# A change to a kernel

A Trainium2 kernel in raw Bass. Each change is traced through the code before it is run; then its result is given, and at the end why.

## The inputs

From the reference program:

~~~python
D_MODEL = 1024
BATCH = 1
SEQ = 256
DEPTH = 2
GRID_W = 64
CTX_LEN = 256
F_GROUPS = 4
F_DIM = 64
F_WIDTH = F_GROUPS * F_DIM
A_HEADS = 4
A_DH = 64
A_DV = 2 * A_DH
A_QK_WIDTH = A_HEADS * 2 * A_DH
A_WIDTH = A_HEADS * A_DV
Q_BLOCK = 128
ROPE_BASE = 10000.0
G_GROUPS = 4
G_DIM = 64
G_WIDTH = G_GROUPS * G_DIM
CHUNK = 128
MIX_WIDTH = F_WIDTH + A_WIDTH + G_WIDTH
IN_COLS = F_WIDTH + 2 * A_QK_WIDTH + A_WIDTH + 2 * G_WIDTH
COL_SPLITS = [F_WIDTH, F_WIDTH + A_QK_WIDTH, F_WIDTH + 2 * A_QK_WIDTH, F_WIDTH + 2 * A_QK_WIDTH + A_WIDTH]
N_EXPERTS = 16
N_EXPERT_GROUPS = 4
EXPERTS_PER_GROUP = N_EXPERTS // N_EXPERT_GROUPS
TOP_K = 2
D_EXPERT = 512
LN_EPS = 1e-5
RMS_EPS = 1e-5
DEEPNORM_ALPHA = (2 * DEPTH) ** 0.25
DEEPNORM_BETA = (8 * DEPTH) ** -0.25
kernel_name = "hybrid_fourier_diffattn_sgu_moe_dit"
_drawn_inputs = setup_inputs
def setup_inputs(seed: int = 0) -> dict:
    key = jax.random.key(seed)
    ks = jax.random.split(key, 22)
    D = D_MODEL
    f32 = jnp.float32
    def nrm(k, shape, scale):
        return jax.random.normal(k, shape, f32) * scale
    return {
        "x": nrm(ks[0], (BATCH, SEQ, D), 1.0),
        "c": nrm(ks[1], (BATCH, D), 1.0),
        "ctx": nrm(ks[2], (BATCH, CTX_LEN, D), 1.0),
        "c_ctx": nrm(ks[3], (D,), 1.0),
        "w_ada": nrm(ks[4], (DEPTH, D, 6 * D), 0.5 * D ** -0.5),
        "b_ada": nrm(ks[5], (DEPTH, 6 * D), 0.02),
        "w_in": nrm(ks[6], (DEPTH, D, IN_COLS), D ** -0.5),
        "w_fourier": nrm(ks[7], (DEPTH, F_GROUPS, F_DIM, F_DIM), F_DIM ** -0.5),
        "diff_lambda": nrm(ks[8], (DEPTH, 4, A_DH), 0.1),
        "diff_subln": 1.0 + nrm(ks[9], (DEPTH, A_DV), 0.02),
        "sgu_ln_g": 1.0 + nrm(ks[10], (DEPTH, G_WIDTH), 0.02),
        "sgu_ln_b": nrm(ks[11], (DEPTH, G_WIDTH), 0.02),
        "sgu_w": nrm(ks[12], (DEPTH, G_GROUPS, CHUNK, CHUNK), CHUNK ** -0.5),
        "sgu_b": 1.0 + nrm(ks[13], (DEPTH, G_GROUPS, CHUNK), 0.02),
        "w_out": nrm(ks[14], (DEPTH, MIX_WIDTH, D), DEEPNORM_BETA * MIX_WIDTH ** -0.5),
        "ln_g": 1.0 + nrm(ks[15], (DEPTH, 2, D), 0.02),
        "ln_b": nrm(ks[16], (DEPTH, 2, D), 0.02),
        "w_router": nrm(ks[17], (D, N_EXPERTS), D ** -0.5),
        "router_bias": nrm(ks[18], (N_EXPERTS,), 0.01),
        "moe_w1": nrm(ks[19], (DEPTH, N_EXPERTS, D, D_EXPERT), D ** -0.5),
        "moe_w3": nrm(ks[20], (DEPTH, N_EXPERTS, D, D_EXPERT), D ** -0.5),
        "moe_w2": nrm(ks[21], (DEPTH, N_EXPERTS, D_EXPERT, D), DEEPNORM_BETA * D_EXPERT ** -0.5),
    }
def setup_inputs(seed=0):
    import zlib
    import numpy as np
    out = dict(_drawn_inputs(seed))
    spreads = {}
    factors = {'b_ada': 2.833,
     'diff_lambda': 8.0,
     'diff_subln': 25.701,
     'sgu_ln_g': 44.147,
     'sgu_ln_b': 36.405,
     'sgu_b': 38.259}
    for name, (base, spread) in spreads.items():
        noise = np.random.default_rng([zlib.crc32(name.encode()), seed]).standard_normal(out[name].shape)
        drawn = base * np.exp(spread * noise) if base else spread * noise
        out[name] = jnp.asarray(drawn.astype(out[name].dtype))
    for name, factor in factors.items():
        out[name] = (out[name] * factor).astype(out[name].dtype)
    return out
~~~

## The kernel

This version passes the check below. Parts that the changes do not touch are left out, as marked.

~~~python
import math
from contextlib import ExitStack
import numpy as np
import concourse.bass as bass
from concourse import mybir
F32 = mybir.dt.float32
I32 = mybir.dt.int32
ALU = mybir.AluOpType
ACT = mybir.ActivationFunctionType
AXX = mybir.AxisListType.X
P = 128
D = 1024
KD = D // P
DEPTH = 2
SEQ = 256
GRID_W = 64
HEADS = 4
DH = 64
NEXP = 16
# ... lines 20 to 22 left out
SLOTS = 6
SCALE = DH ** -0.5
BIG = 1e30
ROWS = 32
# ... lines 27 to 31 left out
CHUNKS = [("q", 256, 512, tiles), ("k", 768, 512, lambda L: 4), ("g", 1792, 512, tiles),
# ... lines 33 to 37 left out
COUNTS = {
# ... lines 39 to 43 left out
    "ln1_norm": tiles, "ln2_norm": tiles, "affine": lambda L: 1,
    "h1_cols": lambda L: 2, "hx_cols": lambda L: 2,
    "mask_ready": lambda L: 1,
    "dest_ready": lambda L: 1, "mixed_ready": tiles,
# ... lines 48 to 64 stand in the diff
    T = tiles(L)
    def ada(cs, L=L):
        out = []
        for n, c in enumerate(cs):
            out.append(("ada", L, c))
# ... lines 70 to 80 stand in the diff
    jobs += [("fT", L, t) for t in range(T)]
    jobs += [("v", L, t) for t in range(4)]
    jobs += [("fU", L, t) for t in range(T)]
    jobs += [("fY", L, s, pr) for s in range(T // 2) for pr in range(2)]
    jobs += [("sg", L, t) for t in range(T)]
    U = len(units(L))
    jobs += [("even",)]
    jobs += [("s", L, u, c) for u in range(2) for c in range(2)]
    for u in range(U):
        if u + 2 < U:
            jobs += [("s", L, u + 2, 0), ("s", L, u + 2, 1)]
# ... lines 92 to 102 left out
    jobs += [("rt", L, T - 1)]
    jobs += [("hx", L, t, hf) for t in range(T) for hf in range(2)]
    jobs += [("rk", L), ("ct", L)]
    jobs += [("moe", L)]
    return jobs
def make_plan():
    fills = [0] * 8
    bank, moe_base = {}, {}
    n = 0
    for L in range(DEPTH):
        for key in plan_layer(L):
# ... lines 114 to 119 stand in the diff
            if key[0] == "moe":
                moe_base[L] = list(fills)
                continue
            b = n % 8
# ... lines 124 to 127 left out
def ring_plan():
# ... lines 129 to 131 left out
    def put(key):
        nonlocal pos
        s = pos % SLOTS
        pos += 1
        fill[s] += 1
# ... lines 137 to 143 stand in the diff
        for c in range(4, 10):
            put(("ada", L, c))
        put(("out", L, 0)), put(("out", L, 1))
        put(("ada", L, 10)), put(("ada", L, 11))
        pos = -(-pos // SLOTS) * SLOTS
        base[L] = list(fill)
# ... lines 150 to 153 left out
def constants():
# ... lines 155 to 164 left out
    col = np.tile(np.arange(GRID_W, dtype=np.float32), SEQ // GRID_W)
# ... lines 166 to 169 left out
    two = lambda w: w.reshape(2, P, -1).transpose(1, 0, 2).reshape(P, -1)
    sel = np.zeros((P, 2))
# ... lines 172 to 180 left out
    at, cols, o = {}, [], 0
    for k, v in parts.items():
        at[k] = (o, o + v.shape[1])
# ... lines 184 to 186 left out
def backbone(nc, x, c, ctx, c_ctx, w_ada, b_ada, w_in, w_fourier, diff_lambda, diff_subln, sgu_ln_g, sgu_ln_b,
             sgu_w, sgu_b, w_out, ln_g, ln_b, w_router, router_bias, moe_w1, moe_w3, moe_w2, const, out):
    CAT = constants()[1]
    BANK, MOE_BASE = make_plan()
# ... lines 191 to 194 left out
    with es:
        def sb(name, shape):
            return es.enter_context(nc.sbuf_tensor(name, shape, F32))
        def sem(name):
            return es.enter_context(nc.semaphore(name))
        X = sb("X", [P, 4, D])
        H = sb("H", [P, 4 * D])
        XT = sb("XT", [P, KD, 512])
        RA = sb("RA", [P, 2048])
        RB = sb("RB", [P, 2048])
# ... lines 205 to 207 left out
        AT = sb("AT", [P, 2, 512])
        W = sb("W", [P, SLOTS, 4096])
        R4 = sb("R4", [P, 2, 512])
        CT = sb("CT", [P, KD, 32])
        CR = sb("CR", [P, 2, KD])
# ... lines 213 to 219 stand in the diff
        SHC = sb("SHC", [P, 2, KD, 2])
        WF = sb("WF", [P, 2, P])
        AB = sb("AB", [P, 2, 2, P])
        SWT = sb("SWT", [P, 4, P])
# ... lines 224 to 227 left out
        WR = sb("WR", [P, KD, NEXP])
        RBIAS = sb("RBIAS", [P, NEXP])
# ... lines 230 to 245 left out
        GATE = sb("GATE", [P, 4, NEXP])
# ... lines 247 to 262 left out
        PS = es.enter_context(nc.psum_tensor("PS", [P, 8, 512], F32))
        def cst(name):
            a, b = CAT[name]
            return C[:, a:b]
        IDENT = cst("ident")
# ... lines 268 to 270 left out
        QR = RA[:, :].rearrange("p (t d) -> p t d", t=4)
        VR = QR
        KR = RB[:, :].rearrange("p (t d) -> p t d", t=4)
        FT = RB[:, 0:1024].rearrange("p (t a c) -> p t a c", t=4, a=2)
        OB = KR
        GR = RC[:, :].rearrange("p (t d) -> p t d", t=4)
# ... lines 277 to 279 left out
        U = EX[:, :, :].rearrange("p t (a b c) -> p t a b c", a=2, b=2)
# ... lines 281 to 285 left out
        XGT = XT[:, 0, 0:8 * ROWS].rearrange("p (k s) -> p k s", k=4)
        ATX = AT[:, 0, 0:4 * ROWS].rearrange("p (k s) -> p k s", k=2)
        UP_PS, TURN_PS, ROWS_PS, DOWN_PS = PS[:, 0, :], PS[:, 2, :], PS[:, 4, :], PS[:, 6, :]
        G2 = H[:, :].rearrange("p (b k d) -> p b k d", b=2, k=2)
        SWR = EX[:, 3, :].rearrange("p (g q) -> p g q", g=4)
        bank_full = [sem(f"bank_full{b}") for b in range(8)]
        bank_free = [sem(f"bank_free{b}") for b in range(8)]
        w_full = [sem(f"w_full{s}") for s in range(SLOTS)]
        S = {name: sem(name) for name in COUNTS}
        x_in = sem("x_in")
        const_in = sem("const_in")
# ... lines 297 to 303 stand in the diff
        wf_zero = sem("wf_zero")
        ln_in = sem("ln_in")
        lamgain_ready = sem("lamgain_ready")
        setup_ready = sem("setup_ready")
        cexp_ready = sem("cexp_ready")
        cT_ready = sem("cT_ready")
        dve_step = sem("dve_step")
        act_step = sem("act_step")
        pool_step = sem("pool_step")
        out_written = sem("out_written")
        lam_exp = sem("lam_exp")
        lam_sum = sem("lam_sum")
        xg_filled = sem("xg_filled")
        y_filled = sem("y_filled")
        xg_scattered = sem("xg_scattered")
        g_in = [sem(f"g_in{b}") for b in range(2)]
        meta_ready = sem("meta_ready")
        weighed = sem("weighed")
        halves_ready = sem("halves_ready")
        per_layer = lambda name: [sem(f"{name}{L}") for L in range(DEPTH)]
# ... lines 324 to 337 left out
        def full(eng, key):
            b, n = BANK[key]
            eng.wait_ge(bank_full[b], n)
            return PS[:, b, :]
        def freed(key):
            return bank_free[BANK[key][0]]
        passed = sem("passed")
# ... lines 345 to 358 left out
        def read(eng, key):
            b, n = BANK[key]
            eng.wait_ge(bank_free[b], n)
        w_src = {}
        for L in range(DEPTH):
# ... lines 364 to 369 left out
        def slot(key):
            s = PLACE[key][0]
            cw = w_src[key][1]
            return W[:, s, 0:KD * cw].rearrange("p (k n) -> p k n", k=KD)
# ... lines 374 to 384 left out
        def req(L, kind, t):
            order = ["sgu", "att", "ln1", "ln2"]
            return sum(4 * tiles(l) for l in range(L)) + order.index(kind) * tiles(L) + t
        block = es.enter_context(nc.Block())
        @block.sync
        def _(sp):
            def moe_load(L, e, n, at):
                s = 3 * e + n
                k = 4 if n < 2 else 2
                dst = W[:, s, :].rearrange("p (q x) -> p q x", q=2)
                src = (moe_w1, moe_w3, moe_w2)[n][L, at, :, :]
# ... lines 396 to 409 stand in the diff
                if key[0] == "moe":
                    L = key[1]
                    T = tiles(L)
                    mb = MOE_BASE[L]
                    for s in sorted(range(SLOTS), key=lambda s: order.index(last[s])):
                        full(sp, last[s])
                        moe_load(L, s // 3, s % 3, s // 3)
                    sp.wait_ge(meta_ready, L + 1)
                    with sp.Fori(1, PAIRS) as i:
                        for e in range(2):
                            through = steps_before(sp, L, 2 * i + (e - 1))
                            sp.wait_ge(up_done[L], through)
                            for n in range(2):
                                moe_load(L, e, n, bass.ds(2 * i + e, 1))
                            sp.wait_ge(down_done[L], through)
                            moe_load(L, e, 2, bass.ds(2 * i + e, 1))
                    last = [("moe", L)] * SLOTS
                    continue
                s, n = PLACE[key]
                if last[s] and last[s][0] == "moe":
                    L0 = last[s][1]
                    done = up_done[L0] if s % 3 < 2 else down_done[L0]
                    sp.wait_ge(done, steps_of_layer(sp, L0) if s >= 3 else steps_before(sp, L0, NEXP - 1))
                elif last[s]:
                    full(sp, last[s])
# ... lines 435 to 444 stand in the diff
            pool.memset(HALF[:, :], -0.5).then_inc(pool_step, 1)
            pool.wait_ge(pool_step, 1)
            def params(L):
                if L:
                    pool.wait_ge(S["on_ready"], val("on_ready", L - 1, tiles(L - 1) - 1))
                    pool.wait_ge(S["sgu_ready"], val("sgu_ready", L - 1, tiles(L - 1) - 1))
                pool.dma_start(LM[:, :, :].rearrange("p a d -> p (a d)"),
                               diff_lambda[L].rearrange("a d -> (a d)").partition_broadcast(P)).then_inc(layer_small_in, 16)
                pool.dma_start(GAIN[:, :], diff_subln[L].partition_broadcast(P)).then_inc(layer_small_in, 16)
                pool.dma_start(SG[:, 0, :], sgu_ln_g[L].partition_broadcast(P)).then_inc(layer_small_in, 16)
                pool.dma_start(SG[:, 1, :], sgu_ln_b[L].partition_broadcast(P)).then_inc(layer_small_in, 16)
# ... lines 456 to 462 left out
            def load_ln(L, j):
                if j:
                    pool.wait_ge(S["affine"], val("affine", L, 0))
                pool.dma_start(LNR[:, 0, :], ln_g[L, j].partition_broadcast(P)).then_inc(ln_in, 16)
                pool.dma_start(LNR[:, 1, :], ln_b[L, j].partition_broadcast(P)).then_inc(ln_in, 16)
# ... lines 468 to 477 left out
            def experts(L):
# ... lines 479 to 484 left out
                pool.wait_ge(S["dest_ready"], val("dest_ready", L, 0))
# ... lines 486 to 493 left out
                def load_rows(n, b):
                    for q in range(2):
                        pool.dma_start(XRAW[b][ROWS * q:ROWS * q + ROWS, :], part_of_rows(xg_rows, n, slice(512 * q, 512 * q + 512)))                            .then_inc(rows_in[b][L], 16)
                def store_rows(n, b):
                    for q in range(4):
                        pool.dma_start(part_of_rows(y_rows, n, slice(256 * q, 256 * q + 256)), YO[b][ROWS * q:ROWS * q + ROWS, :])                            .then_inc(y_written[b][L], 16)
# ... lines 500 to 528 left out
                for b, half in enumerate(steps_by_half(pool, L)):
# ... lines 530 to 532 left out
                for t in range(T):
                    if t >= 2:
                        rstd(req(L, "ln2", t - 2), 1)
                        pool.wait_ge(S["mixed_ready"], val("mixed_ready", L, t - 2))
                    for k in range(2):
                        pool.indirect_dma_start(out=G2[:, t % 2, k, :], out_offset=None, in_=y_rows[0:BLOCKS * ROWS, :],
                                                in_offset=bass.IndirectOffsetOnAxis(ap=DEST[:, t, k:k + 1], axis=0))\
# ... lines 540 to 545 stand in the diff
            for L in range(DEPTH):
                if L == 0:
                    pool.wait_ge(x_in, 32)
                    pool.dma_start(xg_rows[0:BLOCKS * ROWS, :].rearrange("(n p) d -> p n d", p=P),
                                   X[:, 0, :].unsqueeze(1).to_broadcast([P, BLOCKS * ROWS // P, D])).then_inc(xg_filled, 16)
                    pool.dma_start(y_rows[NEXP * ROWS:BLOCKS * ROWS, :].rearrange("(n p) d -> p n d", p=P),
                                   X[:, 0, :].unsqueeze(1).to_broadcast([P, (BLOCKS - NEXP) * ROWS // P, D])).then_inc(y_filled, 16)
                rstds(L, "sgu")
                rstds(L, "att")
                full(pool, ("s", L, len(units(L)) - 1, 1))
                load_ln(L, 0)
                rstds(L, "ln1")
                experts(L)
                if L + 1 < DEPTH:
# ... lines 560 to 580 stand in the diff
                        key = ("mod", L, c_, r)
                        ps = full(act, key)
                        if c_ == 10 and r == 0:
                            act.wait_ge(S["ln1_norm"], val("ln1_norm", L, tiles(L) - 1))
                        copy(GT[:, r, 512 * (c_ % 2):512 * (c_ % 2) + 512], ps, freed(key))
            def modulated(key, kind, t):
                ps = full(act, key)
                hf = key[3]
                for k in range(4):
                    n = 4 * hf + k
                    ins = nc.scalar.activation(XT[:, n, P * t:P * t + P], ps[:, P * k:P * k + P], ACT.Identity,
                                               bias=MB[:, kind, n, t // 2:t // 2 + 1], scale=MA[:, kind, n, t // 2:t // 2 + 1])
                ins.then_inc(freed(key), 1)
            def lambdas(L):
                act.wait_ge(lam_sum, L + 1)
                nc.scalar.activation(LAM[:, 2:4], LAM[:, 0:2], ACT.Exp).then_inc(lam_exp, 1)
            def weigh(L, t):
                g_wait(act, L, t)
                g0 = G2[:, t % 2, 0, :]
                nc.scalar.activation(g0, g0, ACT.Copy, scale=WK2[:, t, 0:1]).then_inc(weighed, 1)
# ... lines 601 to 610 stand in the diff
                            act.wait_ge(S["h1_cols"], val("h1_cols", L, hf))
                            modulated(job + (hf,), 0, t)
                        if L and t + 2 < 4:
                            weigh(L - 1, t + 2)
                    elif job[0] in ("q", "k"):
                        copy((QR if job[0] == "q" else KR)[:, job[2], :], full(act, job), freed(job))
                if L == 0:
                    lambdas(0)
                for t in range(T):
                    key = ("g", L, t)
                    ps = full(act, key)
                    nc.scalar.activation(GR[:, t, :], ps, ACT.Gelu_apprx_tanh)\
                        .then_inc(freed(key), 1)
# ... lines 624 to 626 left out
                for t in range(T):
                    key = ("qT", L, t)
                    ps = full(act, key).rearrange("p (h t) -> p h t", h=HEADS)
                    nc.scalar.activation(QT[:, :, P * t:P * t + P], ps, ACT.Copy, scale=SCALE).then_inc(freed(key), 1)
# ... lines 631 to 641 left out
                def exps(u):
                    t, h = UN[u]
                    nk = 512 if t < 2 else 256
                    act.wait_ge(S["bias_ready"], val("bias_ready", L, u))
                    if u >= 2:
                        full(act, ("aT", L, u - 2))
                    for cc in range(2):
                        key = ("s", L, u, cc)
                        ps = full(act, key)
                        ins = nc.scalar.activation(EX[:, 2 * (u % 2) + cc, 0:nk], ps[:, 0:nk], ACT.Exp,
                                                   bias=NB[:, u % 2, cc:cc + 1],
                                                   accum_out=SM[:, u % 2, cc:cc + 1]).then_inc(freed(key), 1)
# ... lines 654 to 735 left out
            for t in range(2):
                act.wait_ge(S["ln2_norm"], val("ln2_norm", DEPTH - 1, t))
                act.dma_start(out[0, P * t:P * t + P, :], X[:, t, :]).then_inc(out_written, 16)
            act.wait_ge(out_written, 32)
        @block.vector
        def _(dve):
            steps = [0]
            def link(ins):
                steps[0] += 1
                ins.then_inc(dve_step, 1)
                dve.wait_ge(dve_step, steps[0])
# ... lines 747 to 753 stand in the diff
            dve.tensor_tensor(CT[:, :, 0:2].rearrange("p k s -> p s k"), CE[:, :, :], CR[:, :, :], ALU.mult).then_inc(cT_ready, 1)
            def lam(L):
                dve.wait_ge(layer_small_in, 16 * LAYER_DMAS * (L + 1))
                for j in range(2):
# ... lines 758 to 763 left out
                link(dve.tensor_tensor(LAM[:, 4:5], LAM[:, 2:3], LAM[:, 3:4], ALU.subtract))
                link(dve.tensor_scalar(LAM[:, 6:7], LAM[:, 4:5], -1.0, -LAM_INIT[L], ALU.mult, ALU.add))
                link(dve.tensor_scalar(GAIN[:, :], GAIN[:, :], 1.0 - LAM_INIT[L], None, ALU.mult))
            JUNK2 = JUNK[:, 0:DH]
# ... lines 768 to 776 stand in the diff
                ks = slice(4 * hf, 4 * hf + 4)
                ps = full(dve, key)[:, 0:8].rearrange("p (k s) -> p k s", s=2)
                plain = L == 0 and kind == 0
                if c_ % 6 < 2:
                    if L and hf == 0:
                        read(dve, ("hT", L - 1, 3, 1) if kind == 0 else ("xT", L - 1, tiles(L - 1) - 1, 1))
                    dve.tensor_copy((MB if plain else SHC)[:, kind, ks, :], ps).then_inc(freed(key), 1)
                    return
                name = ("h1_cols", "hx_cols")[kind]
                if plain:
                    dve.tensor_scalar(MA[:, kind, ks, :], ps, 1.0, None, ALU.add).then_inc(freed(key), 1)
                    read(dve, ("col", L, c_ - 2))
                    read(dve, key)
                    dve.sem_inc(S[name], 1)
                    return
                gain, offset = (LNC[:, n, L if kind else L - 1, 1 - kind, ks].unsqueeze(2).to_broadcast([P, 4, 2]) for n in range(2))
                link(dve.scalar_tensor_tensor(out=MA[:, kind, ks, :], in0=ps, scalar=1.0, in1=gain, op0=ALU.add, op1=ALU.mult))
                dve.scalar_tensor_tensor(out=MB[:, kind, ks, :], in0=ps, scalar=1.0, in1=offset, op0=ALU.add, op1=ALU.mult)\
                    .then_inc(freed(key), 1)
                read(dve, ("col", L, c_ - 2))
                read(dve, key)
                dve.tensor_tensor(MB[:, kind, ks, :], MB[:, kind, ks, :], SHC[:, kind, ks, :], ALU.add).then_inc(S[name], 1)
            def ask(r, n, src, scale, eps):
                dve.tensor_scalar(VAR[:, r, 0:n], src, scale, eps, ALU.mult, ALU.add).then_inc(S["var_ready"], 1)
# ... lines 801 to 824 left out
            def rotate(R, t):
                a, b = CAT["rc"][0] + DH * t, CAT["rs"][0] + DH * t
                cos = C[:, a:a + DH].unsqueeze(1).to_broadcast([P, 8, DH])
                rows = R[:, t, :].rearrange("p (n d) -> p n d", d=DH)
                dve.tensor_tensor(EX[:, 0, :].rearrange("p (n d) -> p n d", d=DH), rows, cos, ALU.mult)
                for o in range(2):
                    sw = R[:, t, :].rearrange("p (n a b i) -> p n a b i", a=2, b=2, i=16)[:, :, :, 1 - o, :]
                    sn = C[:, b:b + DH].rearrange("p (a b i) -> p a b i", a=2, b=2)[:, :, o, :]
                    sn = sn.unsqueeze(1).to_broadcast([P, 8, 2, 16])
                    dst = EX[:, 1, :].rearrange("p (n a b i) -> p n a b i", a=2, b=2, i=16)[:, :, :, o, :]
                    ins = dve.tensor_tensor(dst, sw, sn, ALU.mult)
                link(ins)
                return dve.tensor_tensor(R[:, t, :], EX[:, 0, :], EX[:, 1, :], ALU.add)
            def group_weights(L):
                key = ("ab", L)
# ... lines 840 to 854 stand in the diff
                    lam(0)
                dve.wait_ge(const_in, 16)
                for t in range(2):
                    read(dve, ("q", L, t))
                    if t:
                        dve.wait_ge(S["q_rot"], val("q_rot", L, t - 1))
                    rotate(QR, t).then_inc(S["q_rot"], 1)
                for t in range(2):
                    read(dve, ("k", L, t))
                    if t:
                        dve.wait_ge(S["k_rot"], val("k_rot", L, t - 1))
                    else:
                        dve.wait_ge(S["q_rot"], val("q_rot", L, 1))
                    rotate(KR, t).then_inc(S["k_rot"], 1)
                if L:
# ... lines 870 to 876 stand in the diff
                    dve.tensor_copy(KTv[:, :, P * t:P * t + P], ps.rearrange("p (h t) -> p h t", h=HEADS))\
                        .then_inc(freed(key), 1)
                for t in range(T):
# ... lines 880 to 890 left out
                for t in range(T):
                    key = ("fU", L, t)
                    dve.tensor_copy(U[:, t, :, :, :].rearrange("p a b c -> p (a b c)"), full(dve, key))\
                        .then_inc(freed(key), 1)
                for t in range(T):
# ... lines 896 to 900 left out
                    ins.then_inc(freed(key), 1)
# ... lines 902 to 904 left out
                def maxima(u):
                    nk = 512 if UN[u][0] < 2 else 256
                    if u >= 2:
                        read(dve, ("s", L, u - 2, 1))
                        dve.wait_ge(S["bias_ready"], val("bias_ready", L, u - 2))
# ... lines 910 to 959 left out
                for t in range(T):
                    for hf in range(2):
                        cs = slice(512 * hf, 512 * hf + 512)
# ... lines 963 to 1104 left out
                def mix(t):
# ... lines 1106 to 1110 left out
                    link(dve.tensor_tensor(g0, g0, GT[:, t // 2, :], ALU.mult))
                    dve.tensor_tensor(X[:, t, :], X[:, t, :], g0, ALU.add).then_inc(S["mixed_ready"], 1)
                    dve.wait_ge(S["mixed_ready"], val("mixed_ready", L, t))
                    stats(L, "ln2", t)
# ... lines 1115 to 1121 stand in the diff
        def _(pe):
            def claim(key):
                b, n = BANK[key]
                if n > 1:
                    pe.wait_ge(bank_free[b], n - 1)
                return PS[:, b, :], bank_full[b]
            def weights(key):
                s, n = PLACE[key]
                pe.wait_ge(w_full[s], 16 * n)
                return slot(key)
            def spread(L, c_):
                read(pe, ("ada", L, c_))
# ... lines 1134 to 1149 stand in the diff
                    for k in range(KD):
                        a = 32 * (k % 4)
                        mm = pe.matmul(ps[a:a + 32, :], CT[:, k, :], w[:, k, :], start=(k < 4), stop=False,
                                       tile_position=(0, a))
                    for j in range(4):
                        a = 32 * j
# ... lines 1156 to 1164 stand in the diff
                    mm = pe.transpose(ps[:, P * n:P * n + P], piece, IDENT)
                mm.then_inc(done, 1)
            for L in range(DEPTH):
                T = tiles(L)
                def group_weights():
                    pe.wait_ge(layer_in, 16 * WF_DMAS * (L + 1))
                    ps, done = claim(("ab", L))
                    if L:
                        full(pe, ("fU", L - 1, tiles(L - 1) - 1))
                    for pr in range(2):
                        for n, m in enumerate(("cc", "sc")):
                            o = P * (2 * pr + n)
                            mm = pe.matmul(ps[:, o:o + P], cst(m), WF[:, pr, :], start=True, stop=True)
                    mm.then_inc(done, 1)
                    pe.wait_ge(sgu_w_in, 16 * (L + 1))
# ... lines 1180 to 1192 stand in the diff
                        for hf in range(2):
                            read(pe, ("hT", L, t, hf))
                        ps, done = claim((name, L, t))
                        for k in range(KD):
# ... lines 1197 to 1215 stand in the diff
                    read(pe, ("q", L, t))
                    if t < 2:
                        pe.wait_ge(S["q_rot"], val("q_rot", L, t))
                    turn(("qT", L, t), [QR[:, t, P * h:P * h + P] for h in range(HEADS)])
                for t in range(4):
                    read(pe, ("k", L, t))
                    if t < 2:
                        pe.wait_ge(S["k_rot"], val("k_rot", L, t))
                    turn(("kT", L, t), [KR[:, t, P * h:P * h + P] for h in range(HEADS)])
# ... lines 1225 to 1229 left out
                for t in range(T):
                    read(pe, ("fT", L, t))
                    ps, done = claim(("fU", L, t))
                    for pr in range(2):
                        mm = pe.matmul(ps[:, 256 * pr:256 * pr + 256], FT[:, t, pr, :],
                                       AB[:, pr, :, :].rearrange("p b c -> p (b c)"), start=True, stop=True)
                    mm.then_inc(done, 1)
                for s in range(T // 2):
                    for t in (2 * s, 2 * s + 1):
                        read(pe, ("fU", L, t))
                    for pr in range(2):
                        ps, done = claim(("fY", L, s, pr))
                        for n in range(4):
                            kt, m = n // 2, n % 2
                            a = CAT[("cn", "sn")[m]][0] + SEQ * kt
                            mm = pe.matmul(ps[:, 0:SEQ], U[:, 2 * s + kt, pr, m, :], C[:, a:a + SEQ],
                                           start=(n == 0), stop=(n == 3))
                        mm.then_inc(done, 1)
                read(pe, ("swT", L))
                for t in range(T):
                    pe.wait_ge(S["sguv_ready"], val("sguv_ready", L, t))
                    ps, done = claim(("sg", L, t))
                    for g in range(4):
                        mm = pe.matmul(ps[:, 64 * g:64 * g + 64], SWT[:, g, :], GR[:, t, 256 + 64 * g:320 + 64 * g],
                                       start=True, stop=True)
                    mm.then_inc(done, 1)
# ... lines 1256 to 1267 left out
                def results(u):
# ... lines 1269 to 1275 left out
                    for n in range(4 - k0):
                        mm = pe.matmul(ps[:, 0:P], AT[:, u % 2, P * n:P * n + P], VR[:, k0 + n, P * h:P * h + P],
# ... lines 1278 to 1300 left out
                def project_out(t):
                    read(pe, ("gT", L, t))
                    read(pe, ("mT", L, t))
                    for hf in range(2):
                        w = weights(("out", L, hf))
                        ps, done = claim(("o", L, hf, t))
                        for k in range(KD):
                            mm = pe.matmul(ps, XT[:, k, P * t:P * t + P], w[:, k, :],
# ... lines 1309 to 1312 left out
                def route(t):
# ... lines 1314 to 1316 left out
                    for k in range(KD):
                        mm = pe.matmul(ps[:, 0:NEXP], XT[:, k, P * t:P * t + P], WR[:, k, :],
# ... lines 1319 to 1338 left out
                for t in range(T):
                    for n in range(t):
                        pe.matmul(ps[:, NEXP * t:NEXP * t + NEXP], one, GATE[:, n, :], start=(n == 0), stop=False)
                    mm = pe.matmul(ps[:, NEXP * t:NEXP * t + NEXP], cst("before"), GATE[:, t, :], start=(t == 0), stop=True)
                mm.then_inc(done, 1)
                ps, done = claim(("ct", L))
                for t in range(T):
                    mm = pe.matmul(ps[:, 0:NEXP], one, GATE[:, t, :], start=(t == 0), stop=(t == T - 1))
# ... lines 1347 to 1351 left out
                def turn_rows():
                    turned = XG.rearrange("s (d k) -> s k d", k=4)
                    for k in range(4):
                        mm = pe.transpose(ROWS_PS[:, 2 * ROWS * k:2 * ROWS * k + 2 * ROWS], turned[:, k, :],
                                          IDENT[0:2 * ROWS, 0:2 * ROWS])
                    mm.then_inc(rows_turned[L], 1)
                def up(p):
                    for k in range(KD):
                        rows = XGT[:, k % 4, ROWS * (k // 4):ROWS * (k // 4) + ROWS]
                        for n in range(2):
                            for a in range(2):
                                o = ROWS * (2 * n + a)
                                mm = pe.matmul(UP_PS[o:o + ROWS, 0:256], rows,
# ... lines 1365 to 1367 left out
                def turn_act():
                    turned = EXU.rearrange("s (f k) -> s k f", k=2)
                    for k in range(2):
                        mm = pe.transpose(TURN_PS[:, P * k:P * k + P], turned[:, k, :], IDENT)
                    mm.then_inc(act_turned[L], 1)
                def down(p):
                    for k in range(FE // P):
                        rows = ATX[:, k % 2, ROWS * (k // 2):ROWS * (k // 2) + ROWS]
                        for q in range(4):
                            o = ROWS * q
                            mm = pe.matmul(DOWN_PS[o:o + ROWS, 0:256], rows,
# ... lines 1379 to 1454 left out
~~~

## The check

Each version is built for the chip and then run in the instruction-level simulator with its race detector on. The run must end, and the outputs must be finite and agree with the reference within bounds. A version can fail by a data race, a semaphore race, a deadlock, NaN or inf, wrong values, a read of memory that it has not written, or a refusal by the build. The simulator fills memory that was never written with NaN and refuses most reads of bytes that still belong to an earlier tile. The race detector takes semaphore waits and drains, with what follows from them, as order. Queue order serves between TensorE's matmuls and transposes, except in the row-tile case below; on another engine it does not order a compute instruction's write after an earlier compute instruction's read, whatever the distance. It also counts as data races, when nothing orders them, two engines on one PSUM bank and 32-partition quadrant, reads included; two matmuls from different row tiles of one tiling mode into one bank and quadrant; and two Pool instructions in which different Q7 cores both read or both write the same 16 partitions, the cores being counted from each operand's start partition. A wait on an engine's compute instruction covers its earlier compute instructions. Most reads of SBUF or PSUM bytes last written under another tensor's name are refused, padding included.

## Change 1, to the kernel above

~~~diff
--- before.py
+++ after.py
@@ -48,17 +48,24 @@
 }
 def val(name, L, i):
     return sum(COUNTS[name](l) for l in range(L)) + i + 1
+FIRST = [0, 2, 1, 3]
+ORDER = FIRST + list(range(4, 12))
 def is_row(c):
     return c // 2 in (2, 5)
 def mod_jobs(L, c):
     return [("mod", L, c, r) for r in mod_streams(L, c)] if is_row(c) else [("col", L, c)]
+def opening():
+    h = lambda t, hf: ("hT", 0, t, hf)
+    ada = lambda c: ("ada", 0, c)
+    col = lambda c: ("col", 0, c)
+    q = lambda t: ("q", 0, t)
+    return [ada(0), ada(2), col(0), col(2), h(0, 0), h(1, 0), q(0), h(2, 0), q(1), h(3, 0), ada(1), q(2), ada(3), col(1),
+            ("at", 0), q(3), ("at", 2), col(3), h(0, 1), ("at", 5), h(1, 1), h(2, 1), ("at", 2), h(3, 1)] + \
+        [("k", 0, t) for t in range(4)]
 def first_jobs(L):
     T = tiles(L)
     h = lambda t: [("hT", L, t)]
-    if L == 0:
-        out = h(0) + h(1) + [("q", L, 0)] + h(2) + [("q", L, 1)] + h(3)
-    else:
-        out = h(0) + [("q", L, 0)] + h(1) + [("k", L, 0)] + h(2) + [("q", L, 1), ("skip", 2)] + h(3)
+    out = h(0) + [("q", L, 0)] + h(1) + [("k", L, 0)] + h(2) + [("q", L, 1), ("skip", 2)] + h(3)
     done = set(out)
     return out + [(name, L, t) for name, n in (("q", T), ("k", 4)) for t in range(n) if (name, L, t) not in done]
 def plan_layer(L):
@@ -70,11 +77,13 @@
             if n:
                 out += mod_jobs(L, cs[n - 1])
         return out + mod_jobs(L, cs[-1])
-    jobs = [("lnc", L), ("ab", L), ("swT", L)] if L == 0 else []
-    jobs += ada([0, 1, 2, 3])
-    for job in first_jobs(L):
-        jobs += [job + (hf,) for hf in range(2)] if job[0] == "hT" else [job]
-    jobs += [("ab", L), ("swT", L)] if L else []
+    if L == 0:
+        jobs = [("lnc", L)] + opening()
+    else:
+        jobs = ada(FIRST)
+        for job in first_jobs(L):
+            jobs += [job + (hf,) for hf in range(2)] if job[0] == "hT" else [job]
+    jobs += [("ab", L), ("swT", L)]
     for name, _, _, n in CHUNKS[2:4]:
         jobs += [(name, L, t) for t in range(n(L))]
     jobs += [("qT", L, t) for t in range(T)] + [("kT", L, t) for t in range(4)]
@@ -114,6 +123,9 @@
             if key[0] == "skip":
                 n += key[1]
                 continue
+            if key[0] == "at":
+                n += (key[1] - n) % 8
+                continue
             if key[0] == "even":
                 n += n % 2
                 continue
@@ -137,7 +149,7 @@
         place[key] = (s, fill[s])
         order.append(key)
     for L in range(DEPTH):
-        for c in range(4):
+        for c in FIRST:
             put(("ada", L, c))
         for name, *_ in CHUNKS:
             put(("in", L, name))
@@ -213,7 +225,7 @@
         CE = sb("CE", [P, 2, KD])
         C = sb("C", [P, NCONST])
         BA = sb("BA", [12 * DEPTH, 512])
-        LNV = sb("LNV", [4 * DEPTH * KD, P])
+        LNV = sb("LNV", [(4 * DEPTH + 2) * KD, P])
         LNC = sb("LNC", [P, 2, DEPTH, 2, KD])
         MA = sb("MA", [P, 2, KD, 2])
         MB = sb("MB", [P, 2, KD, 2])
@@ -297,7 +309,8 @@
         ba_in = sem("ba_in")
         ln_cols_in = sem("ln_cols_in")
         sgu_w_in = sem("sgu_w_in")
-        c_in = sem("c_in")
+        c_turned = sem("c_turned")
+        q_first_in = sem("q_first_in")
         router_in = sem("router_in")
         layer_in = sem("layer_in")
         layer_small_in = sem("layer_small_in")
@@ -396,14 +409,16 @@
                 src = src.rearrange("(q p k) n -> p q (k n)", q=2, p=P) if isinstance(at, int) else \
                     src.rearrange("o (q p k) n -> p (o q) (k n)", q=2, p=P)
                 sp.dma_start(dst, src).then_inc(w_full[s], 16)
-            with nc.allow_non_contiguous_dma("two vectors, as columns"):
-                sp.dma_start(CR[:, 0, :], c[0].rearrange("(k p) -> p k", p=P)).then_inc(c_in, 16)
-                sp.dma_start(CR[:, 1, :], c_ctx.rearrange("(k p) -> p k", p=P)).then_inc(c_in, 16)
-            sp.dma_start(BA[:, :], b_ada.rearrange("l (c n) -> (l c) n", n=512)).then_inc(ba_in, 16)
-            sp.dma_start(C[:, :], const).then_inc(const_in, 16)
             for n, vec in enumerate((ln_g, ln_b)):
                 o = 2 * DEPTH * KD * n
                 sp.dma_start(LNV[o:o + 2 * DEPTH * KD, :], vec.rearrange("l j (k p) -> (l j k) p", p=P)).then_inc(ln_cols_in, 16)
+            for n, vec in enumerate((c[0], c_ctx)):
+                o = (4 * DEPTH + n) * KD
+                sp.dma_start(LNV[o:o + KD, :], vec.rearrange("(k p) -> k p", p=P)).then_inc(ln_cols_in, 16)
+            sp.dma_start(C[:, :], const).then_inc(const_in, 16)
+            sp.dma_start(BA[:, :], b_ada.rearrange("l (c n) -> (l c) n", n=512)).then_inc(ba_in, 16)
+            sp.dma_start(X[:, 0:2, :], x[0].rearrange("(t p) d -> p t d", p=P)).then_inc(x_in, 16)
+            sp.dma_start(X[:, 2:4, :], ctx[0].rearrange("(t p) d -> p t d", p=P)).then_inc(x_in, 16)
             last = [None] * SLOTS
             order = [last_job(key) for key in RING if key[0] != "moe"]
             for key in RING:
@@ -435,10 +450,15 @@
                 if key == ("in", key[1], "f") and key[1]:
                     for b in range(2):
                         sp.wait_ge(g_in[b], 16 * sum(tiles(l) for l in range(key[1])))
+                rows = slice(0, KD)
+                if key == ("ada", 0, 1):
+                    q = ("in", 0, "q")
+                    sp.dma_start(slot(q)[:, 0:KD // 2, :], w_src[q][0].rearrange("(k p) n -> p k n", p=P)[:, 0:KD // 2, :])\
+                        .then_inc(q_first_in, 16)
                 if key == ("in", 0, "q"):
-                    sp.dma_start(X[:, 0:2, :], x[0].rearrange("(t p) d -> p t d", p=P)).then_inc(x_in, 16)
-                    sp.dma_start(X[:, 2:4, :], ctx[0].rearrange("(t p) d -> p t d", p=P)).then_inc(x_in, 16)
-                sp.dma_start(slot(key), w_src[key][0].rearrange("(k p) n -> p k n", p=P)).then_inc(w_full[s], 16)
+                    rows = slice(KD // 2, KD)
+                sp.dma_start(slot(key)[:, rows, :], w_src[key][0].rearrange("(k p) n -> p k n", p=P)[:, rows, :])\
+                    .then_inc(w_full[s], 16)
                 last[s] = last_job(key)
         @block.gpsimd
         def _(pool):
@@ -540,6 +560,7 @@
                             .then_inc(g_in[t % 2], 16)
                 for t in range(T - 2, T):
                     rstd(req(L, "ln2", t), 1)
+            full(pool, ("ada", 0, 3))
             params(0)
             load_sgu_w(0)
             pool.wait_ge(const_in, 16)
@@ -560,21 +581,22 @@
                     load_sgu_w(L + 1)
         @block.scalar
         def _(act):
-            act.wait_ge(const_in, 16)
+            act.wait_ge(c_turned, 1)
+            nc.scalar.activation(CE[:, :, :], CR[:, :, :], ACT.Exp, scale=-1.0).then_inc(cexp_ready, 1)
+            full(act, ("ada", 0, 3))
             act.dma_start(WR[:, :, :], w_router.rearrange("(k p) e -> p k e", p=P)).then_inc(router_in, 16)
             act.dma_start(RBIAS[:, :], router_bias.partition_broadcast(P)).then_inc(router_in, 16)
-            act.wait_ge(c_in, 32)
-            nc.scalar.activation(CE[:, :, :], CR[:, :, :], ACT.Exp, scale=-1.0).then_inc(cexp_ready, 1)
             def copy(dst, src, done):
                 nc.scalar.activation(dst, src, ACT.Copy).then_inc(done, 1)
             def last_mod(L, c_):
-                return mod_jobs(L, c_ - 2)[-1] if c_ >= 2 else mod_jobs(L - 1, c_ + 10)[-1]
+                n = ORDER.index(c_)
+                return mod_jobs(L, ORDER[n - 2])[-1] if n >= 2 else mod_jobs(L - 1, ORDER[n + 10])[-1]
             def ada_rows(L, cs):
                 for c_ in cs:
                     key = ("ada", L, c_)
                     ps = full(act, key)
                     full(act, last_mod(L, c_))
-                    copy(R4[:, c_ % 2, :], ps, freed(key))
+                    copy(R4[:, ORDER.index(c_) % 2, :], ps, freed(key))
             def gates(L, cs):
                 for c_ in cs:
                     for r in mod_streams(L, c_):
@@ -601,10 +623,19 @@
             for L in range(DEPTH):
                 T = tiles(L)
                 if L:
-                    ada_rows(L, [0, 1, 2, 3])
+                    ada_rows(L, FIRST)
                     weigh(L - 1, 0)
                     weigh(L - 1, 1)
-                for job in first_jobs(L):
+                if L == 0:
+                    for hf in range(2):
+                        act.wait_ge(S["h1_cols"], val("h1_cols", L, hf))
+                        for t in range(4):
+                            modulated(("hT", L, t, hf), 0, t)
+                    for t in range(T):
+                        copy(QR[:, t, :], full(act, ("q", L, t)), freed(("q", L, t)))
+                    for t in range(4):
+                        copy(KR[:, t, :], full(act, ("k", L, t)), freed(("k", L, t)))
+                for job in first_jobs(L) if L else []:
                     if job[0] == "hT":
                         t = job[2]
                         for hf in range(2):
@@ -747,7 +778,12 @@
             link(dve.memset(T2[:, :], 0.0))
             dve.memset(WF[:, :, :].rearrange("p a b -> p (a b)"), 0.0).then_inc(wf_zero, 1)
             link(dve.memset(CT[:, :, :].rearrange("p a b -> p (a b)"), 0.0))
-            dve.wait_ge(c_in, 32)
+            key = ("lnc", 0)
+            ps = full(dve, key)
+            dve.tensor_copy(CR[:, :, :].rearrange("p s k -> p (s k)"), ps[:, 4 * DEPTH * KD:(4 * DEPTH + 2) * KD]).then_inc(c_turned, 1)
+            dve.tensor_copy(LNC[:, :, :, :, :].rearrange("p a l j k -> p (a l j k)"), ps[:, 0:4 * DEPTH * KD])\
+                .then_inc(freed(key), 1)
+            dve.wait_ge(c_turned, 1)
             dve.wait_ge(cexp_ready, 1)
             link(dve.tensor_scalar(CE[:, :, :], CE[:, :, :], 1.0, None, ALU.add))
             link(dve.reciprocal(CE[:, :, :], CE[:, :, :]))
@@ -768,9 +804,10 @@
             def ada_copy(L, c_):
                 key = ("ada", L, c_)
                 ps = full(dve, key)
-                if c_ >= 2:
-                    full(dve, mod_jobs(L, c_ - 2)[-1])
-                dve.tensor_copy(R4[:, c_ % 2, :], ps).then_inc(freed(key), 1)
+                n = ORDER.index(c_)
+                if n >= 2:
+                    full(dve, mod_jobs(L, ORDER[n - 2])[-1])
+                dve.tensor_copy(R4[:, n % 2, :], ps).then_inc(freed(key), 1)
             def columns(L, c_):
                 key = ("col", L, c_)
                 kind, hf = c_ // 6, c_ % 2
@@ -840,15 +877,11 @@
                 dve.tensor_copy(AB[:, :, :, :].rearrange("p a b c -> p (a b c)"), full(dve, key)).then_inc(freed(key), 1)
                 key = ("swT", L)
                 dve.tensor_copy(SWT[:, :, :].rearrange("p a b -> p (a b)"), full(dve, key)).then_inc(freed(key), 1)
-            key = ("lnc", 0)
-            dve.tensor_copy(LNC[:, :, :, :, :].rearrange("p a l j k -> p (a l j k)"), full(dve, key)[:, 0:4 * DEPTH * KD])\
-                .then_inc(freed(key), 1)
-            group_weights(0)
-            ada_copy(0, 0)
-            for c_ in range(1, 4):
-                ada_copy(0, c_)
-                columns(0, c_ - 1)
-            columns(0, 3)
+            for pair in (FIRST[0:2], FIRST[2:4]):
+                for c_ in pair:
+                    ada_copy(0, c_)
+                for c_ in pair:
+                    columns(0, c_)
             for L in range(DEPTH):
                 T = tiles(L)
                 if L == 0:
@@ -870,7 +903,7 @@
                     for t in range(T):
                         read(dve, ("hT", L, t, 1))
                         residual(L - 1, 1, t)
-                    group_weights(L)
+                group_weights(L)
                 for t in range(4):
                     key = ("kT", L, t)
                     ps = full(dve, key)
@@ -1115,7 +1148,7 @@
                 for t in range(T):
                     mix(t)
                     if t == 0 and L + 1 < DEPTH:
-                        for c_ in range(4):
+                        for c_ in FIRST:
                             columns(L + 1, c_)
                     normalise(L, "ln2", t, S["ln2_norm"])
         @block.tensor
@@ -1134,16 +1167,22 @@
                 if not is_row(c_):
                     ps, done = claim(("col", L, c_))
                     for m in range(4):
-                        mm = pe.matmul(ps[:, 2 * m:2 * m + 2], R4[:, c_ % 2, P * m:P * m + P], cst("sel"), start=True, stop=True)
+                        mm = pe.matmul(ps[:, 2 * m:2 * m + 2], R4[:, ORDER.index(c_) % 2, P * m:P * m + P], cst("sel"), start=True, stop=True)
                     mm.then_inc(done, 1)
                     return
                 for r in mod_streams(L, c_):
                     ps, done = claim(("mod", L, c_, r))
                     a = CAT["sel"][0] + r
-                    pe.matmul(ps, C[:, a:a + 1].to_broadcast([P, P]), R4[:, c_ % 2, :], start=True, stop=True)\
+                    pe.matmul(ps, C[:, a:a + 1].to_broadcast([P, P]), R4[:, ORDER.index(c_) % 2, :], start=True, stop=True)\
                         .then_inc(done, 1)
             def ada(L, cs):
                 for n, c_ in enumerate(cs):
+                    ada_product(L, c_)
+                    if n:
+                        spread(L, cs[n - 1])
+                spread(L, cs[-1])
+            def ada_product(L, c_):
+                if True:
                     ps, done = claim(("ada", L, c_))
                     w = weights(("ada", L, c_))
                     row = IDENT[0:12 * DEPTH, 12 * L + c_:12 * L + c_ + 1].to_broadcast([12 * DEPTH, 32])
@@ -1156,9 +1195,6 @@
                         mm = pe.matmul(ps[a:a + 32, P * j:P * j + P], row, BA[:, P * j:P * j + P],
                                        start=False, stop=True, tile_position=(0, a))
                     mm.then_inc(done, 1)
-                    if n:
-                        spread(L, cs[n - 1])
-                spread(L, cs[-1])
             def turn(key, pieces):
                 ps, done = claim(key)
                 for n, piece in enumerate(pieces):
@@ -1180,13 +1216,14 @@
                     turn(("swT", L), [SWR[:, g, :] for g in range(4)])
                 if L == 0:
                     pe.wait_ge(const_in, 16)
-                    pe.wait_ge(ln_cols_in, 32)
+                    pe.wait_ge(ln_cols_in, 64)
                     ps, done = claim(("lnc", L))
-                    pe.transpose(ps[:, 0:4 * DEPTH * KD], LNV[:, :], IDENT[0:4 * DEPTH * KD, 0:4 * DEPTH * KD]).then_inc(done, 1)
-                    group_weights()
+                    n = (4 * DEPTH + 2) * KD
+                    pe.transpose(ps[:, 0:n], LNV[:, :], IDENT[0:n, 0:n]).then_inc(done, 1)
                     pe.wait_ge(cT_ready, 1)
                     pe.wait_ge(ba_in, 16)
-                ada(L, [0, 1, 2, 3])
+                else:
+                    ada(L, FIRST)
                 def project(name, c0, cw, n, only=None):
                     w = weights(("in", L, name))
                     for t in range(n(L)) if only is None else (only,):
@@ -1197,19 +1234,44 @@
                             mm = pe.matmul(ps[:, 0:cw], XT[:, k, P * t:P * t + P], w[:, k, :],
                                            start=(k == 0), stop=(k == KD - 1))
                         mm.then_inc(done, 1)
-                for job in first_jobs(L):
+                def q_half(t, hf):
+                    q = ("q", L, t)
+                    read(pe, ("hT", L, t, hf))
+                    if hf:
+                        w, (b, _) = weights(("in", L, "q")), BANK[q]
+                        ps, done = PS[:, b, :], bank_full[b]
+                    else:
+                        pe.wait_ge(q_first_in, 16)
+                        w = slot(("in", L, "q"))
+                        ps, done = claim(q)
+                    for k in range(4 * hf, 4 * hf + 4):
+                        mm = pe.matmul(ps, XT[:, k, P * t:P * t + P], w[:, k, :], start=(k == 0), stop=(k == KD - 1))
+                    if hf:
+                        mm.then_inc(done, 1)
+                if L == 0:
+                    pe.wait_ge(x_in, 32)
+                    for job in opening():
+                        if job[0] == "ada":
+                            ada_product(L, job[2])
+                        elif job[0] == "col":
+                            spread(L, job[2])
+                        elif job[0] == "q":
+                            q_half(job[2], 0)
+                        elif job[0] == "hT":
+                            t, hf = job[2:]
+                            turn(job, [X[:, t, 512 * hf + P * k:512 * hf + P * k + P] for k in range(4)])
+                    for t in range(T):
+                        q_half(t, 1)
+                    project(*CHUNKS[1])
+                for job in first_jobs(L) if L else []:
                     if job[0] == "hT":
                         t = job[2]
-                        if L == 0:
-                            pe.wait_ge(x_in, 32)
-                        else:
-                            pe.wait_ge(S["ln2_norm"], val("ln2_norm", L - 1, t))
+                        pe.wait_ge(S["ln2_norm"], val("ln2_norm", L - 1, t))
                         for hf in range(2):
                             turn(("hT", L, t, hf), [X[:, t, 512 * hf + P * k:512 * hf + P * k + P] for k in range(4)])
                     elif job[0] != "skip":
                         project(*CHUNKS["qk".index(job[0])], only=job[2])
-                if L:
-                    group_weights()
+                group_weights()
                 for ch in CHUNKS[2:4]:
                     project(*ch)
                 for t in range(T):
~~~

### Trace

1. The diff in order.
   - `FIRST`, `ORDER` and `opening()` fix the new job order 0, 2, 1, 3 and the layer 0 opening list.
   - `first_jobs` keeps only its layer 1 form.
   - `plan_layer` puts `lnc`, then the opening, then `ab` and `swT`.
   - `make_plan` gains `("at", b)`, which moves `n` to bank b.
   - The ring places `ada` 0, 2, 1, 3 in slots 0 to 3.
   - `LNV` grows from 64 to 80 rows.
   - `c_in` is replaced by `c_turned`, and `q_first_in` is new.
   - On sync, `c` and `c_ctx` go into `LNV`, `X` loads earlier, and the first half of the q weights has its own DMA.
   - Pool gets `full(pool, ("ada", 0, 3))` before `params(0)`.
   - ACT gets `c_turned`, the exp, `full(act, ("ada", 0, 3))`, then the router DMAs. `R4` is indexed by `ORDER`, and layer 0 `hT` runs half by half.
   - DVE turns `lnc` into `CR` and `LNC`, takes `ada_copy` and `columns` in pairs, and moves `group_weights`.
   - PE splits `ada_product` from `spread`, adds `q_half`, and walks `opening()`.

2. Banks for layer 0, one position per job from n=0:
   - lnc 0, ada0 1, ada2 2, col0 3, col2 4, h(0,0) 5, h(1,0) 6, q0 7;
   - h(2,0) 8 (bank 0), q1 9 (bank 1), h(3,0) 10 (bank 2), ada1 11 (bank 3), q2 12 (bank 4), ada3 13 (bank 5), col1 14 (bank 6);
   - `("at", 0)` moves n to 16, q3 bank 0; `("at", 2)` gives col3 18, bank 2; h(0,1) 19, bank 3;
   - `("at", 5)` gives h(1,1) 21, bank 5; h(2,1) 22, bank 6; `("at", 2)` gives h(3,1) 26, bank 2;
   - k0 to k3 are 27 to 30, banks 3 to 6; ab is 31, bank 7; swT is 32, bank 0.

   The increment itself stands in left-out lines 124 to 127, but `b = n % 8` and the fill counts used by `claim` fix its meaning.

3. Is an open q group disturbed before its second half? q0 holds bank 7 (15 and 23 skipped), q1 bank 1 (17 and 25 skipped), q2 bank 4 (20 skipped), q3 bank 0 (24 skipped). No `start=True` lands in those banks between the halves. The Trainium skill says that clearing written bits is confined to one bank, so the partial sums survive. Closed by the three `at` entries around `q(3)` and `h(2, 1)`.

4. Constants and columns. `ln_cols_in` gets two vectors of `ln_g`/`ln_b` and two of `c`/`c_ctx`, 4 x 16 = 64, matching `pe.wait_ge(ln_cols_in, 64)`. Rows 0..31, 32..63, 64..71 and 72..79 fill all 80 rows. The transpose gives columns 64..79 in (s k) order, which is what `CR` takes. DVE waits `c_turned` before it reads `CR`; ACT waits it too. The removed `act.wait_ge(const_in, 16)` is implied, since `c_turned` follows the PE transpose, which follows `const_in`. Clean.

5. Weights of q. Slot 4 is untouched before; the DMA on `("ada", 0, 1)` fills k 0..3 with `q_first_in` 16, and the later one fills k 4..7 with `w_full[4]` 16. `q_half(t, 0)` waits the first and `q_half(t, 1)` the second. Every wait has exactly one producer.

6. `R4` reuse. Slots by `ORDER.index`: ada0 in 0, ada2 in 1, ada1 in 0, ada3 in 1. DVE waits `full` of col0 before ada1 and of col2 before ada3. c=4 waits for col1 and c=5 for col3. For layer 1, indices 0 and 1 wait on jobs 10 and 11. Consistent.

7. ACT at the start. Its program order is now:
   - `act.wait_ge(c_turned, 1)`;
   - the exp on `CE`, incrementing `cexp_ready`;
   - `full(act, ("ada", 0, 3))`;
   - the two router DMAs;
   - in the layer loop, `act.wait_ge(S["h1_cols"], ...)` and `modulated(("hT", L, t, hf), 0, t)`.

   `full` executes `eng.wait_ge(bank_full[b], n)`. From step 2, ada3 is the second fill of bank 5 (h(0,0) is the first), so ACT waits for `bank_full[5] >= 2` before any `modulated`. Can PE reach that without ACT?

8. PE by hand. lnc, then `cT_ready` and `ba_in` arrive (the exp was already issued). ada0 and ada2 go to banks 1 and 2. DVE copies them, and PE spreads col0 and col2 into banks 3 and 4. DVE's `columns(0, 0)` and `columns(0, 2)` run and `h1_cols` becomes 1. PE turns h(0,0) into bank 5, so `bank_full[5]` is 1, and h(1,0) into bank 6.

   Next in `opening()` is `q(0)`, hence `q_half(0, 0)`, whose first wait is `read(pe, ("hT", L, t, hf))`: `bank_free[5] >= 1`. That increment comes only from `ins.then_inc(freed(key), 1)` in `modulated`, on ACT. ACT stands at `bank_full[5] >= 2`. PE stands at `bank_free[5] >= 1`. Neither moves.

9. Could another increment raise `bank_full[5]` to 2? Only PE's `claim`ed jobs raise it, and the next one in bank 5 is ada3, six entries after q0 in PE's order. Even past `q_half`, `claim(("ada", 0, 3))` waits `bank_free[5] >= 1`, the same ACT increment. The distance from h(0,0) to ada3 is exactly eight positions, so the shared bank does not depend on the starting n. Both paths close the same cycle.

10. The other engines. Pool sits at `full(pool, ("ada", 0, 3))` for the same count, so `params(0)` never starts; in itself that wait would be harmless, since nothing needed for ada3 comes from Pool. DVE stops in `ada_copy(0, 1)`, waiting for ada1, which PE issues after q0. Sync later waits for jobs that PE never finishes.

11. Remaining places, briefly. `h1_cols` is 1 after column 2 and 2 after column 3, as ACT expects. Layer 1 `columns` order 0, 2, 1, 3 matches the plan, and h(3,1) is still the last layer 0 use of `MA` and `MB`. `group_weights` order on PE and DVE agrees with `ab` and `swT` after k. `SWR` in `EX[:, 3, :]` does not overlap the rotation's `EX[:, 0]` and `EX[:, 1]`. No second fault shows in these lines.

12. Weighing. The one fault found is the cycle of steps 7 to 9: ACT waits for ada3 before it evacuates h(0,0), while PE needs h(0,0) evacuated before q0 and therefore before ada3. It follows from each engine's in-order waits, so timing cannot avoid it, and it comes before any output or later race. The forecast is a deadlock early in layer 0, with ACT, PE, DVE and Pool all waiting.

Verdict before the run: it deadlocks (chance of passing: 2 in 100).

### Result

The version deadlocked.

~~~text
DeadlockException: Deadlock detected!
simulate(): machine quiescent with 5 timeline(s) still parked — deadlock:
  Core 0: PE waits for ACT, ACT waits for PE.
  The program has branches, so an instruction said to be still to come may never run.
  Core 0: PE is stuck at I-3545 (EventSemaphore, just before kernel.py:1248): bank_free5 (Sem113) is 0 and must be >= 1. ACT I-1112 (Activation, kernel.py:613) would add 1, but comes 6 instructions after I-1105, where ACT is stuck; 36 more instructions would add to it.
  Core 0: ACT is stuck at I-1105 (DMACopy, kernel.py:587): bank_full5 (Sem105) is 1 and must be >= 2. PE I-3601 (Matmult, kernel.py:1195) would add 1, but comes 48 instructions after I-3545, where PE is stuck; 35 more instructions would add to it.
  Core 0: PL is stuck at I-340 (DMACopy, kernel.py:471): bank_full5 (Sem105) is 1 and must be >= 2. PE I-3601 (Matmult, kernel.py:1195) would add 1, but comes 48 instructions after I-3545, where PE is stuck; 35 more instructions would add to it.
  Core 0: DVE is stuck at I-2003 (EventSemaphore, just before kernel.py:810): bank_full3 (Sem103) is 1 and must be >= 2. PE I-3580 (Matmult, kernel.py:1195) would add 1, but comes 30 instructions after I-3545, where PE is stuck; 36 more instructions would add to it.
  Core 0: SP is stuck at I-72 (DMACopy, kernel.py:460): bank_full3 (Sem103) is 1 and must be >= 2. PE I-3580 (Matmult, kernel.py:1195) would add 1, but comes 30 instructions after I-3545, where PE is stuck; 36 more instructions would add to it.
~~~

## Trying a fix

Steps 7 to 9 found this fault: ACT at I-1105 needs `bank_full5` at 2, ada3's fill; PE at I-3545 needs `bank_free5` at 1, h(0,0)'s evacuation. The router loads must keep their place behind ada3 but stand after ACT's `modulated` calls. Pool's matching wait is harmless.

~~~diff
--- before.py
+++ after.py
@@ -584,7 +584,4 @@
             act.wait_ge(c_turned, 1)
             nc.scalar.activation(CE[:, :, :], CR[:, :, :], ACT.Exp, scale=-1.0).then_inc(cexp_ready, 1)
-            full(act, ("ada", 0, 3))
-            act.dma_start(WR[:, :, :], w_router.rearrange("(k p) e -> p k e", p=P)).then_inc(router_in, 16)
-            act.dma_start(RBIAS[:, :], router_bias.partition_broadcast(P)).then_inc(router_in, 16)
             def copy(dst, src, done):
                 nc.scalar.activation(dst, src, ACT.Copy).then_inc(done, 1)
@@ -632,4 +629,7 @@
                         for t in range(4):
                             modulated(("hT", L, t, hf), 0, t)
+                    full(act, ("ada", 0, 3))
+                    act.dma_start(WR[:, :, :], w_router.rearrange("(k p) e -> p k e", p=P)).then_inc(router_in, 16)
+                    act.dma_start(RBIAS[:, :], router_bias.partition_broadcast(P)).then_inc(router_in, 16)
                     for t in range(T):
                         copy(QR[:, t, :], full(act, ("q", L, t)), freed(("q", L, t)))
~~~

ACT now evacuates h(0,0) to h(3,0) on the first `h1_cols` count, so PE can pass q0 and reach ada3. The second count already follows ada3, so the moved wait cannot block. Both loads still add 32 to `router_in`, long before routing. Claims through k3, ab and swT close by hand. The remaining risk is a hidden fault in the reordered opening, such as the moved `group_weights`, or in left-out lines. Chance of passing: 82 in 100.

The patched version passed the check.

The run confirms that the cycle is gone and that no second fault stood behind it in the simulator; the patched version was not run on a chip. The patch cures the fault. The moved `full` adds no order, since `h1_cols` at 2 already implies ada3. The router DMAs now also follow all eight `modulated` calls of layer 0's `hT`. With the wait kept, they could stand between the two halves of those calls, so the try's "must" holds only for the first three of the four calls of the first half.

## Why change 1 failed

An engine's stream passes a wait only when the semaphore reaches its value, and here each increment lies behind the other engine's wait, as the code and the message show. The Trainium skill's page on debugging hangs lists unsatisfiable semaphore waits as a cause of hangs, so a chip would hang too (not run). Before the change, ACT's opening waits, on `const_in` and `c_in`, were fed by sync's DMAs alone.

The trace in hindsight. The forecast was right, and by the true cause: steps 7 to 9 decided it.

Step 3 is false in "the three `at` entries": `opening()` has four, `("at", 0)`, `("at", 2)`, `("at", 5)`, `("at", 2)`. Its skipped positions are right.

Step 11 is false in "h(3,1) is still the last layer 0 use of `MA` and `MB`": that holds for kind 0 only. For kind 1, `columns` guards with `("xT", L - 1, tiles(L - 1) - 1, 1)`.

Step 12's list of waiting engines omits SP, the fifth one parked. Step 2 rested on a left-out increment, which the bank 5 and bank 3 counts support. The patched version keeps Pool's wait, which bears out step 10's statement that it is harmless in itself.

To carry over. When a wait is put into an engine's stream, for instance to delay DMAs, find the semaphore count it stands for (here a bank and its fill number), and check that none of the work that must come before that count, on any engine, needs an increment this engine issues after the wait.
